# A change to a kernel

A Trainium2 kernel in raw Bass. Each change is traced through the code before it is run; then its result is given, and at the end why.

## The inputs

From the reference program:

~~~python
D_MODEL = 1024
BATCH = 1
SEQ = 512
DEPTH = 2
A_HEADS = 4
A_NOPE = 64
A_ROPE = 32
A_V = 64
Q_LORA = 192
KV_LORA = 128
ROPE_THETA = 10000.0
B_HEADS = 4
B_DIM = 64
DILATED_PATTERNS = ((128, 1), (512, 4), (2048, 16))
DIL_BLOCK = 128
C_HEADS = 4
C_DIM = 64
IDX_HEADS = 8
IDX_DIM = 32
IDX_TOPK_MAX = 256
D_HEADS = 4
D_QK = 32
D_V = 64
BRANCH_WIDTH = 256
MIX_WIDTH = 4 * BRANCH_WIDTH
NUM_BUCKETS = 32
MAX_DISTANCE = 2048
BIAS_HEADS = B_HEADS + C_HEADS + D_HEADS
Q_BLOCK = 128
NEG_INF = -1e30
EPS = 1e-6
SPLIT_SIZES = (
    Q_LORA, KV_LORA, A_ROPE, BRANCH_WIDTH,
    BRANCH_WIDTH, BRANCH_WIDTH, BRANCH_WIDTH, BRANCH_WIDTH,
    BRANCH_WIDTH, BRANCH_WIDTH, BRANCH_WIDTH, IDX_HEADS * IDX_DIM, IDX_DIM, IDX_HEADS, BRANCH_WIDTH,
    2 * D_HEADS * D_QK, 2 * D_HEADS * D_QK, D_HEADS * D_V, BRANCH_WIDTH,
)
IN_COLS = sum(SPLIT_SIZES)
kernel_name = "hybrid_mla_dilated_dsa_diff_parallel_heads"
_drawn_inputs = setup_inputs
def setup_inputs(seed: int = 0) -> dict:
    key = jax.random.key(seed)
    ks = jax.random.split(key, 12)
    nrm = jax.random.normal
    return {
        "x": nrm(ks[0], (BATCH, SEQ, D_MODEL), jnp.float32),
        "w_in": nrm(ks[1], (DEPTH, D_MODEL, IN_COLS), jnp.float32) * D_MODEL ** -0.5,
        "w_out": nrm(ks[2], (DEPTH, MIX_WIDTH, D_MODEL), jnp.float32) * MIX_WIDTH ** -0.5,
        "norm_pre": 1.0 + 0.05 * nrm(ks[3], (DEPTH, D_MODEL), jnp.float32),
        "norm_post": 1.0 + 0.05 * nrm(ks[4], (DEPTH, D_MODEL), jnp.float32),
        "mla_q_norm": 1.0 + 0.05 * nrm(ks[5], (DEPTH, Q_LORA), jnp.float32),
        "mla_kv_norm": 1.0 + 0.05 * nrm(ks[6], (DEPTH, KV_LORA), jnp.float32),
        "mla_w_uq": nrm(ks[7], (DEPTH, Q_LORA, A_HEADS * (A_NOPE + A_ROPE)), jnp.float32) * Q_LORA ** -0.5,
        "mla_w_ukv": nrm(ks[8], (DEPTH, KV_LORA, A_HEADS * (A_NOPE + A_V)), jnp.float32) * KV_LORA ** -0.5,
        "diff_lambda": 0.1 * nrm(ks[9], (DEPTH, 4, D_QK), jnp.float32),
        "diff_subln": 1.0 + 0.05 * nrm(ks[10], (DEPTH, D_V), jnp.float32),
        "rel_bias": 0.5 * nrm(ks[11], (NUM_BUCKETS, BIAS_HEADS), jnp.float32),
    }
def setup_inputs(seed=0):
    import zlib
    import numpy as np
    out = dict(_drawn_inputs(seed))
    spreads = {}
    factors = {'mla_q_norm': 3.823}
    for name, (base, spread) in spreads.items():
        noise = np.random.default_rng([zlib.crc32(name.encode()), seed]).standard_normal(out[name].shape)
        drawn = base * np.exp(spread * noise) if base else spread * noise
        out[name] = jnp.asarray(drawn.astype(out[name].dtype))
    for name, factor in factors.items():
        out[name] = (out[name] * factor).astype(out[name].dtype)
    return out
~~~

## The kernel

This version passes the check below. Parts that the changes do not touch are left out, as marked.

~~~python
from contextlib import ExitStack
import numpy as np
import concourse.bass as bass
from concourse import mybir
F32 = mybir.dt.float32
F32R = mybir.dt.float32r
ALU = mybir.AluOpType
ACT = mybir.ActivationFunctionType
AX_X = mybir.AxisListType.X
P = 128
DEPTH, SEQ, DM = 2, 512, 1024
NB = SEQ // P
KC = DM // P
HD = 64
HEADS = 4
A_QK, A_ROPE, QL, KVL = 96, 32, 192, 128
# ... lines 17 to 20 left out
EPS = 1e-6
# ... lines 22 to 52 left out
GO_W = DM // NGO
# ... lines 54 to 57 left out
SEL_BLOCKS = (3, 2, 1)
N_CONSTS = 12
TOPK_ROUNDS = 3 * TOPK // 8
BRANCHES = "DBCA"
# ... lines 62 to 71 stand in the diff
TOFF = [sum(P * (NB - k) for k in range(kb)) for kb in range(NB)]
HEAD_UNITS = [("u", 0), ("u", 1), ("unit", "cv", 0), ("u", 2), ("unit", "cv", 1), ("u", 3), ("unit", "cv", 2),
              ("unit", "cv", 3)]
FIRST_START = [("hmean", 0), ("hnorm", 0), ("u", 0), ("hmean", 1), ("half", 0), ("hnorm", 1), ("hmean", 2), ("u", 1),
               ("unit", "cv", 0), ("hnorm", 2), ("hmean", 3), ("half", 1), ("u", 2), ("unit", "cv", 1), ("hnorm", 3),
               ("half", 2), ("u", 3), ("unit", "cv", 2), ("half", 3), ("unit", "cv", 3)]
NEXT_START = [
# ... lines 79 to 81 left out
    [("u", 1), 3, ("hmean", 3), ("half", 0), ("unit", "cv", 0), ("half", 1), ("u", 2), ("hnorm", 3), ("unit", "cv", 1),
     ("half", 2), ("u", 3), ("unit", "cv", 2), ("half", 3), ("unit", "cv", 3)]
]
SCHEDULE = """
# ... lines 86 to 105 stand in the diff
    rounds = 0
    for words in SCHEDULE.replace("\n", ",").split(","):
        words = words.split()
        if not words:
            continue
        step = tuple(int(w) if w.isdigit() else w for w in words)
# ... lines 112 to 122 left out
        for tb in range(NB):
# ... lines 124 to 127 left out
SEQUENCE = sequence()
def units_of(step):
    k = step[0]
    if k == "u":
        return ["dve", "dve"]
    if k == "unit":
# ... lines 134 to 140 stand in the diff
    if k == "aup_head":
        return ["dve"]
    if k == "aup":
        return ["dve", "act"]
# ... lines 145 to 153 left out
UNIT_AT, UNIT_READER, UNIT_HIGH, UNIT_TURNED = {}, [], [], []
for _s in STEPS:
    UNIT_AT[_s] = len(UNIT_READER)
# ... lines 157 to 159 left out
NU = len(UNIT_READER)
def emptied(n, who):
    full, rest = divmod(n + 1, NU)
    return full * UNIT_READER.count(who) + UNIT_READER[:rest].count(who)
# ... lines 164 to 170 stand in the diff
NS_IDX = IDXH * (NB - 1)
NSJ = NB * sum(MAPS)
S_AT = [NB * sum(MAPS[:j]) for j in range(NJ + 1)]
NS = NS_IDX + NSJ
# ... lines 175 to 197 left out
    at = {("u", 2): [1], ("unit", "cv", 3): [2], ("y01",): [NGI + 3], ("y", 0): [NG]}
# ... lines 199 to 209 left out
def trunk(nc, x, w_in, w_out, norm_pre, norm_post, mla_q_norm, mla_kv_norm, mla_w_uq, mla_w_ukv,
# ... lines 211 to 217 left out
    with ExitStack() as ctx:
# ... lines 219 to 225 left out
        def at(name, room_name, shape, dt, skip=0):
            return nc.alloc_sbuf_tensor_at(name, shape, dt, offset=arena[room_name] + skip)
        KB = 1024
# ... lines 229 to 255 left out
        mix = at("mix", "uT", [P, 2, KC, SEQ], F32R)
        gate = at("gate", "gate", [P, KC, SEQ], F32)
        probs = [at(f"probs{i}", f"probs{i}", [P, PACK], F32) for i in range(4)]
        turned = [at(f"turned{i}", f"turned{i}", [P, PACK], F32) for i in range(2)]
# ... lines 260 to 267 left out
        staging = at("staging", "staging", [P, 2, 2, SEQ], F32R)
        tokq = [at(f"tokq{i}", "staging", [P, HEADS, A_QK], F32, skip=1536 * i) for i in range(2)]
        tokk = [at(f"tokk{i}", "staging", [P, HEADS, A_QK], F32, skip=3072 + 1536 * i) for i in range(2)]
        ropet = at("ropet", "staging", [P, HEADS, A_ROPE], F32, skip=6144)
# ... lines 272 to 282 stand in the diff
        mask = at("mask", "mask", [P, SEQ], F32)
        latq = at("latq", "latent", [P, 2, SEQ], F32)
        wuq = at("wuq", "wuq", [P, 2, HEADS * A_QK], F32)
        wukv = at("wukv", "wukv", [P, HEADS * P], F32)
# ... lines 287 to 298 left out
        wide = [at(f"wide{i}", "wide", [P, NB, 2, HD], F32, skip=2 * KB * i) for i in range(2)]
        tiny_at = [arena["small"]]
        def tiny(name, shape):
            n = (4 * int(np.prod(shape[1:])) + 31) // 32 * 32
            t = nc.alloc_sbuf_tensor_at(name, shape, F32, offset=tiny_at[0])
            tiny_at[0] += n
            assert tiny_at[0] <= top[0]
            return t
        ident = tiny("ident", [P, P])
# ... lines 308 to 310 left out
        best = tiny("best", [P, 8])
        negmax = tiny("negmax", [P, 4, 2, NB])
        sums = tiny("sums", [P, 4, 2, NB])
        inv = tiny("inv", [P, 4, 2, NB])
# ... lines 315 to 321 stand in the diff
        asum = tiny("asum", [P, 2, NB])
        lamdot = tiny("lamdot", [P, DEPTH, 2])
        neglam = tiny("neglam", [P, DEPTH])
        subln = tiny("subln", [P, DEPTH])
        gq = tiny("gq", [P, DEPTH, 2])
        gkv = tiny("gkv", [P, DEPTH])
        bank = ctx.enter_context(nc.psum_tensor("bank", [P, 8, 512], F32))
        WORK, SCORE, TURN, PV = 0, 2, 5, 7
        gspread = bank[:, TURN:TURN + 2, :].rearrange("p b c -> p (b c)")
        def unit_bank(n):
            l, i = divmod(n, NU)
            if UNIT_TURNED[i]:
                return SCORE + i % 2
            if i == NU - 1:
                return WORK + 1
            return WORK + (l * (NU - sum(UNIT_TURNED)) + i - sum(UNIT_TURNED[:i])) % 2
        def sem(name):
            return ctx.enter_context(nc.semaphore(name))
# ... lines 340 to 346 left out
        h_updated, h_stored = sem("h_updated"), sem("h_stored")
        gpre_loaded, gpost_loaded, a_loaded = sem("gpre_loaded"), sem("gpost_loaded"), sem("a_loaded")
        w_loaded = [sem(f"w_loaded{i}") for i in range(SLOTS)]
        w_high_done, w_low_done = sem("w_high_done"), sem("w_low_done")
        half_loaded, half_high, half_low = sem("half_loaded"), sem("half_high"), sem("half_low")
        grow_loaded, gspread_ready = sem("grow_loaded"), sem("gspread_ready")
        squares_summed, means_ready, roots_ready = sem("squares_summed"), sem("means_ready"), sem("roots_ready")
        u_ready = sem("u_ready")
        unit_ready, high_written = sem("unit_ready"), sem("high_written")
        emptied_by = {"act": sem("emptied_by_act"), "dve": sem("emptied_by_dve")}
        parts_stored = [sem(f"parts_stored{i}") for i in range(2)]
        stack_loaded = [sem(f"stack_loaded{i}") for i in range(len(STACKED))]
        scores_ready, relu_done, index_added = sem("scores_ready"), sem("relu_done"), sem("index_added")
        select_done, bias_ready = sem("select_done"), sem("bias_ready")
        shifted, exp_done, probs_ready = sem("shifted"), sem("exp_done"), sem("probs_ready")
        asum_stored, asum_loaded = sem("asum_stored"), sem("asum_loaded")
# ... lines 363 to 369 stand in the diff
        vector_step, lam_exp = sem("vector_step"), sem("lam_exp")
        out_stored = sem("out_stored")
        def wait_unit_emptied(eng, n):
            who = UNIT_READER[n % NU]
            eng.wait_ge(emptied_by[who], emptied(n, who))
        def wait_w_loaded(eng, g):
            eng.wait_ge(w_loaded[g % SLOTS], 16 * sum(len(GROUPS[i % NG][1]) if i % NG < NGI else 1
                                                      for i in range(g % SLOTS, g + 1, SLOTS)))
        def wait_w_used(eng, g):
            l, i = divmod(g, NG)
            if i < NGI:
                eng.wait_ge(unit_ready, l * NU + LAST_UNIT[i] + 1)
            else:
                eng.wait_ge(y_ready, y_count(l, i - NGI, NB - 1))
        def jobs_scored(l, j):
# ... lines 385 to 394 stand in the diff
        ctx.enter_context(nc.allow_non_contiguous_dma(reason="norm weights of a few hundred elements, turned"))
        block = ctx.enter_context(nc.Block())
        @block.sync
        def _(sp):
# ... lines 399 to 416 left out
            def spread(row, n):
# ... lines 418 to 543 left out
        def _(pool):
# ... lines 545 to 567 left out
            for l, step in SEQUENCE:
# ... lines 569 to 572 left out
                if step[0] == "fill":
# ... lines 574 to 579 left out
                    for q in range(1, NB):
                        ins = nc.gpsimd.tensor_tensor(buf[:, POFF[q]:POFF[q] + WID[q]],
# ... lines 582 to 585 left out
        def _(act):
# ... lines 587 to 622 left out
            for l, step in SEQUENCE:
# ... lines 624 to 628 left out
                if (l, step) in ((0, ("hnorm", 0)), (0, ("u", 0))):
                    half = int(kind == "u")
                    ks, w = slice(4 * half, 4 * half + 4), WIDTH[0]
                    act.wait_ge(w_loaded[0] if half else half_loaded, 16 * len(GROUPS[0][1]))
                    nc.scalar.activation(w_high[:, 0, ks, 0:w], w_raw[:, 0, ks, 0:w], ACT.Copy
                                         ).then_inc(w_high_done if half else half_high, 1)
# ... lines 635 to 638 left out
                if kind == "unit":
                    name, c = step[1:]
                    n = l * NU + UNIT_AT[step]
                    b = bank[:, unit_bank(n), :]
                    scale = {"qi": 1 / 16, "dq": DQK ** -0.5, "cqq": HD ** -0.5, "bq": HD ** -0.5}.get(name, 1.0)
                    if step[1:] in STACKED:
                        s = STACKED.index(step[1:])
# ... lines 646 to 652 stand in the diff
                        act.wait_ge(scores_ready, l * NS + NS_IDX + S_AT[4])
                    act.wait_ge(unit_ready, n + 1)
                    if name in ("cv", "dv", "bv"):
                        v = values[1] if name == "cv" else values[0]
                        if name == "cv":
                            nc.scalar.activation(wi[:, c, :], b[:, 256:264], ACT.Copy)
                        nc.scalar.activation(v[:, c, :], b[:, 0:256], ACT.Copy).then_inc(emptied_by["act"], 1)
                    elif step[1:] == ("cq", 0):
                        nc.scalar.activation(latq[:, 0, :], b, ACT.Copy).then_inc(emptied_by["act"], 1)
                    elif step[1:] == ("cq", 1):
                        nc.scalar.activation(latq[0:96, 1, :], b[0:96, :], ACT.Copy)
                        nc.scalar.activation(kidx[64:96, :], b[96:128, :], ACT.Copy)
                        nc.scalar.activation(kidx[0:32, :], b[96:128, :], ACT.Copy).then_inc(high_written, 1)
                    elif name == "ckv":
                        nc.scalar.activation(latkv[:], b, ACT.Copy).then_inc(emptied_by["act"], 1)
# ... lines 668 to 689 left out
                if kind == "scores":
                    j = step[1]
                    for i in range(step[2], step[3]):
# ... lines 693 to 695 left out
                        nc.scalar.activation(pr, pr, ACT.Exp, bias=negmax[:, j % 4, m, q:q + 1], scale=-1.0,
                                             accum_out=sums[:, j % 4, m, q:q + 1]).then_inc(exp_done, 1)
                if kind == "turn":
                    j, kb = step[1:]
                    jj = l * NJ + j
                    if kb == 0 and jj >= 2:
                        ll, before = divmod(jj - 2, NJ)
                        act.wait_ge(pv_ready, ll * NPV + PV_OF[before] + 1)
                    if kb == 0 and j == 0 and l > 0:
                        act.wait_ge(u_ready, (l + 1) * NB)
                    t = jj * NB + kb
                    w = P * (NB - kb)
# ... lines 708 to 723 stand in the diff
                    wait_unit_emptied(act, l * NU + UNIT_AT[("unit", "ckv", 0)])
                    nc.scalar.activation(sq[:, 0, :], latq[:, 0, :], ACT.Square)
                    nc.scalar.activation(sq[0:64, 1, :], latq[0:64, 1, :], ACT.Square)
                    nc.scalar.activation(sq[:, 2, :], latkv[:], ACT.Square).then_inc(lat_squared, 1)
                if kind == "asums":
                    n = l * NU + UNIT_AT[step]
                    act.wait_ge(unit_ready, n + 1)
                    nc.scalar.activation(arow[:], bank[:, unit_bank(n), :], ACT.Copy).then_inc(emptied_by["act"], 1)
                if kind == "aup":
# ... lines 733 to 735 left out
                    if tb == 0:
                        act.wait_ge(roots_ready, r + 1)
                        act.wait_ge(kr_ready, l + 1)
                        act.wait_ge(pv_ready, l * NPV + PV_OF[7] + 1)
# ... lines 740 to 772 left out
        def _(dve):
            steps = [0]
            def after(ins):
                steps[0] += 1
                ins.then_inc(vector_step, 1)
                dve.wait_ge(vector_step, steps[0])
# ... lines 779 to 786 left out
            def norm_h(l, tb):
                r = ROOT_AT[l, ("hmean", tb)]
                n = l * NU + UNIT_AT[("u", tb)]
                dve.wait_ge(roots_ready, r + 1)
# ... lines 791 to 795 left out
                if tb >= 2:
                    dve.wait_ge(unit_ready, l * NU + UNIT_AT[("u", tb - 2)] + 2)
# ... lines 798 to 800 left out
            def low_u(l, tb):
                for half in range(2):
                    n = l * NU + UNIT_AT[("u", tb)] + half
                    dve.wait_ge(high_written, highs(n))
# ... lines 805 to 810 stand in the diff
                after(nc.vector.tensor_tensor(lampr[:], pair[:, :, :, 0, :], pair[:, :, :, 1, :], ALU.mult))
                nc.vector.tensor_reduce(lamdot[:], lampr[:], AX_X, ALU.add).then_inc(lam_dots, 1)
            def lambdas():
                dve.wait_ge(lam_exp, 1)
# ... lines 815 to 824 left out
            def normalise(l, j):
                dve.wait_ge(exp_done, l * NSJ + S_AT[j + 1])
                bufs = probs_buffers(j)
                i = j % 4
                if MAPS[j] == 2:
# ... lines 830 to 835 stand in the diff
                                                             coef[:, i, q:q + 1], probs[bufs[0]][:, sl],
                                                             ALU.mult, ALU.add)
                    ins.then_inc(probs_ready, 1)
                else:
                    nc.vector.reciprocal(inv[:, i, 0], sums[:, i, 0]).then_inc(inv_ready, 1)
            for l, step in SEQUENCE:
# ... lines 842 to 848 left out
                if (l, step) in ((0, ("hnorm", 0)), (0, ("u", 0))):
                    half = int(kind == "u")
# ... lines 851 to 864 left out
                if kind == "unit" and UNIT_READER[UNIT_AT[step]] == "dve":
# ... lines 866 to 870 left out
                    if name == "cq":
                        ins = nc.vector.tensor_tensor(kidx[32:64, :], b[96:128, :], kidx[0:32, :].bitcast(F32),
                                                      ALU.subtract)
                    elif name[0] == "g":
                        k = 2 * "abcd".index(name[1]) + c
                        ins = nc.vector.scalar_tensor_tensor(gate[:, k, :], gate[:, k, :], 1.0, b, ALU.add, ALU.mult)
                    else:
# ... lines 878 to 883 left out
                        ins = nc.vector.scalar_tensor_tensor(lo, b, scale, hi.bitcast(F32), ALU.mult, ALU.subtract)
                    ins.then_inc(emptied_by["dve"], 1)
                if kind == "idx":
                    h = step[1]
                    for q in SEL_BLOCKS:
# ... lines 889 to 892 left out
                        before = mask[:, SEQ - WID[q]:SEQ] if h == 0 else row
# ... lines 894 to 907 left out
                if kind == "scores":
                    j = step[1]
                    br, h = JOBS[j]
# ... lines 911 to 914 left out
                    elif last_user(j) is not None:
                        dve.wait_ge(turn_ready, NB * (l * NJ + last_user(j) + 1))
# ... lines 917 to 925 left out
                                                       ).then_inc(shifted, 1)
                if kind == "norm":
                    normalise(l, step[1])
                if kind == "spread":
# ... lines 930 to 973 stand in the diff
                    dve.wait_ge(a_loaded, 48 * (l + 1))
                    nc.vector.tensor_scalar(wuq[:, 0, :], wuq[:, 0, :], gq[:, l, 0:1], A_QK ** -0.5, ALU.mult, ALU.mult)
                    nc.vector.tensor_scalar(wuq[0:QL - P, 1, :], wuq[0:QL - P, 1, :], gq[0:QL - P, l, 1:2],
                                            A_QK ** -0.5, ALU.mult, ALU.mult)
                    nc.vector.tensor_scalar(wukv[:], wukv[:], gkv[:, l:l + 1], None, ALU.mult).then_inc(a_folded, 1)
                    dve.wait_ge(asum_loaded, 32 * (l + 1))
                    after(nc.vector.tensor_scalar(means[:, r % 2, 0:4], asum[:, 0, :], 1.0 / QL, EPS, ALU.mult, ALU.add))
                    nc.vector.tensor_scalar(means[:, r % 2, 4:8], asum[:, 1, :], 1.0 / KVL, EPS, ALU.mult, ALU.add
                                            ).then_inc(means_ready, 1)
                    dve.wait_ge(unit_ready, n + 1)
# ... lines 984 to 991 left out
                if kind == "aup":
# ... lines 993 to 1009 left out
                    nc.vector.tensor_tensor(rot, rot, ropet[:], ALU.add).then_inc(tokq_ready, 1)
                if kind == "mix":
                    k = step[1]
                    dve.wait_ge(mix_high, l * KC + MIX_ORDER.index(k) + 1)
                    nc.vector.tensor_tensor(mix[:, 1, k, :], gate[:, k, :], mix[:, 0, k, :].bitcast(F32),
                                            ALU.subtract).then_inc(mix_low, 1)
                if kind == "y":
                    tb = step[1]
# ... lines 1018 to 1025 stand in the diff
                    r = ROOT_AT[l, ("y", tb)]
                    if tb == 0:
                        dve.wait_ge(gpost_loaded, 16 * (l + 1))
                    nc.vector.tensor_tensor(yg[:, tb, :], bank[:, 2 * tb:2 * tb + 2, :].rearrange("p b c -> p (b c)"),
                                            gpost[:], ALU.mult).then_inc(y_emptied, 1)
                    dve.wait_ge(roots_ready, r + 1)
                    dve.wait_ge(y_emptied, l * NB + tb + 1)
                    dve.wait_ge(h_loaded[tb], 16 * (l + 2))
                    nc.vector.scalar_tensor_tensor(hX[:, tb, :], yg[:, tb, :], roots[:, r, 0:1], hX[:, tb, :],
                                                   ALU.mult, ALU.add).then_inc(h_updated, 1)
        @block.tensor
        def _(pe):
            def work_bank(n):
                before = n - 1
# ... lines 1040 to 1044 left out
            def score_bank(l, i):
                n = l * NS + i
                if n >= 3:
                    ll, ii = divmod(n - 3, NS)
# ... lines 1049 to 1053 left out
            def turn_in(l, tb):
# ... lines 1055 to 1058 left out
                for half in range(2):
                    b = work_bank(n + half)
                    for k in range(4):
                        c = (4 * half + k) * P
                        ins = nc.tensor.transpose(b[:, k * P:(k + 1) * P], u[tb % 2][:, c:c + P], ident[:])
# ... lines 1064 to 1068 left out
            def output(l, c, tb, first=0, last=KC):
# ... lines 1070 to 1074 left out
                for i in range(first, last):
# ... lines 1076 to 1078 left out
                    ins = three(b, mix[:, 0, k, ts], mix[:, 1, k, ts], w_high[:, s, k, 0:GO_W],
# ... lines 1080 to 1084 left out
            for half in range(2):
                ins = nc.tensor.matmul(bank[:, TURN + half, :], ones_row[:], grow[:, 512 * half:512 * (half + 1)],
# ... lines 1087 to 1089 left out
            for l, step in SEQUENCE:
# ... lines 1091 to 1114 left out
                if kind == "unit":
# ... lines 1116 to 1124 left out
                    for k in range(4 if name == "cv" else 0, KC):
# ... lines 1126 to 1129 left out
                        else:
                            cs = slice(c * P, (c + 1) * P)
                            ins = three(b, w_high[:, s, k, cs], w_low[:, s, k, cs], uT[:, 0, k, :], uT[:, 1, k, :],
# ... lines 1133 to 1148 left out
                if kind == "scores":
                    j = step[1]
                    br, h = JOBS[j]
# ... lines 1152 to 1158 left out
                    for i in range(step[2], step[3]):
# ... lines 1160 to 1162 left out
                        if br == "D":
                            st = dqk[h // 2]
                            pair = 2 * (h % 2) + m
                            ins = nc.tensor.matmul(b, st[0:96, 0, pair, qs], st[0:96, 1, pair, ks],
                                                   start=True, stop=True)
                        elif br == "A":
                            ins = nc.tensor.matmul(b, aqk[0:A_QK, 0, h, qs], aqk[0:A_QK, 1, h, ks],
                                                   start=True, stop=True)
                        else:
                            qk = cqk if br == "C" else bqk
                            rows = slice(HD * (h % 2), HD * (h % 2) + HD)
                            ins = three(b, qk[rows, 0, 0, h // 2, qs], qk[rows, 0, 1, h // 2, qs],
                                        qk[rows, 1, 0, h // 2, ks], qk[rows, 1, 1, h // 2, ks], True, True)
                        ins.then_inc(scores_ready, 1)
                if kind == "turn":
                    j, kb = step[1:]
# ... lines 1179 to 1188 left out
                    for q in range(kb, NB):
                        if kb == 0 and JOBS[j][0] != "D":
                            pe.wait_ge(exp_done, l * NSJ + S_AT[j] + q + 1)
                        ins = nc.tensor.transpose(bank[:, TURN + t % 2, (q - kb) * P:(q - kb + 1) * P],
                                                  buf[:, POFF[q] + kb * P:POFF[q] + (kb + 1) * P], ident[:])
                    ins.then_inc(turn_ready, 1)
                if kind == "pv":
                    i = step[1]
                    j = PV_JOBS[i][0]
                    br, h = JOBS[j]
                    v = values[1] if br == "C" else values[0]
# ... lines 1200 to 1237 stand in the diff
                                                  wide[step[1] % 2][:, q].rearrange("p h d -> p (h d)"), ident[:])
                    ins.then_inc(unit_ready, 1)
                if kind == "asums":
                    n = l * NU + UNIT_AT[step]
                    pe.wait_ge(lat_squared, l + 1)
# ... lines 1243 to 1245 left out
                    nc.tensor.matmul(b[0:HD, :], ones[0:QL - P, :], sq[0:QL - P, 1, :], start=False, stop=True
                                     ).then_inc(unit_ready, 1)
                if kind == "aup_head":
# ... lines 1249 to 1251 left out
                    for tb in range(NB):
                        ins = nc.tensor.transpose(b[:, tb * A_ROPE:(tb + 1) * A_ROPE],
# ... lines 1254 to 1266 left out
                if kind == "aturn":
                    tb = step[1]
                    n = l * NU + UNIT_AT[step]
                    for i, tok in enumerate((tokq, tokk)):
# ... lines 1271 to 1275 left out
                        for h in range(HEADS):
                            ins = nc.tensor.transpose(b[0:A_QK, h * P:(h + 1) * P], tok[tb % 2][:, h, :], ident[:])
# ... lines 1278 to 1318 left out
    inv = (np.float32(10000.0) ** (-np.arange(0, A_ROPE, 2, dtype=np.float32) / np.float32(A_ROPE))).astype(np.float32)
# ... lines 1320 to 1338 left out
~~~

## The check

Each version is built for the chip and then run in the instruction-level simulator with its race detector on. The run must end, and the outputs must be finite and agree with the reference within bounds. A version can fail by a data race, a semaphore race, a deadlock, NaN or inf, wrong values, a read of memory that it has not written, or a refusal by the build. The simulator fills memory that was never written with NaN and refuses most reads of bytes that still belong to an earlier tile.

## Change 1, to the kernel above

~~~diff
--- before.py
+++ after.py
@@ -62,10 +62,10 @@
 JOBS = [(b, h) for b in BRANCHES for h in range(HEADS)]
 NJ = len(JOBS)
 MAPS = [2 if b == "D" else 1 for b, _ in JOBS]
-PV_JOBS = [(j,) for j in range(HEADS)] + [(j, j + 1) for j in range(HEADS, NJ, 2)]
+PV_JOBS = [(j, j + 1) for j in range(0, NJ, 2)]
 PV_OF = {j: i for i, jobs in enumerate(PV_JOBS) for j in jobs}
 NPV = len(PV_JOBS)
-NWIDE = NPV - HEADS
+NPD = HEADS // 2
 WID = [P * (q + 1) for q in range(NB)]
 POFF = [P * q * (q + 1) // 2 for q in range(NB)]
 PACK = POFF[-1] + WID[-1]
@@ -86,20 +86,20 @@
     unit cq 0, unit cq 1, unit qi 0, unit qi 1, unit dq 0, idx 0, unit dq 1, idx 1, unit dv 0, idx 2, unit dv 1, idx 3, unit dv 2, idx 4, unit dv 3, idx 5, unit dk 0, idx 6, idx 7, topk 1, unit dk 1, topk 3, unit gd 0
     scores 0 0 2, topk 4, unit gd 1, scores 0 2 5, topk 2, unit gb 0, scores 0 5 7, scores 0 7 8, norm 0, unit gb 1, turn 0 0
     scores 1 0 1, scores 1 1 4, topk 2, turn 0 1, unit ckv 0, topk 1, scores 1 4 7, turn 0 2, turn 0 3, scores 1 7 8, topk 2
-    scores 2 0 2, norm 1, unit bq 0, scores 2 2 3, topk 1, unit bq 1, turn 1 0, turn 1 1, scores 2 3 6, pv 0, scores 2 6 8, norm 2, turn 1 2, turn 1 3, unit bk 0, turn 2 0, turn 2 1
-    scores 3 0 1, scores 3 1 4, turn 2 2, topk 4, unit bk 1, scores 3 4 6, pv 1, scores 3 6 8, turn 2 3, dsquares 0, norm 3, dscale 0, squares_a
-    scores 4 0 3, unit cqq 0, turn 3 0, dnorm 0, scores 4 3 4, topk 5, turn 3 1, pv 2, unit cqq 1, turn 3 2
-    scores 5 0 2, turn 3 3, topk 1, unit ck 0, turn 4 0, norm 4, turn 4 1, topk 1, scores 5 2 4, topk 1, turn 4 2, turn 4 3, topk 1, pv 3, topk 1, topk 1, topk 1, unit ck 1, topk 1
-    scores 6 0 1, unit bv 0, topk 1, unit bv 1, unit bv 2, norm 5, dsquares 1, scores 6 1 4, dscale 1, topk 1, turn 5 0, turn 5 1, asums, topk 1, topk 2, unit bv 3, topk 1, topk 1, topk 1, wide 4, dnorm 1
-    scores 7 0 3, topk 1, topk 2, turn 5 2, fill 8, norm 6, turn 5 3, topk 1, unit gc 0, fill 9, topk 3, scores 7 3 4, unit gc 1, norm 7, turn 6 0, fill 10, spread 4, fill 11, pv 4, turn 6 1, turn 6 2
-    scores 8 0 2, turn 6 3, turn 7 0, scores 8 2 4, wide 5, turn 7 1, unit ga 0, aload, turn 7 2, turn 7 3, spread 5, pv 5
+    scores 2 0 2, norm 1, unit bq 0, scores 2 2 3, topk 1, unit bq 1, turn 1 0, turn 1 1, scores 2 3 6, turn 1 2, turn 1 3, scores 2 6 8, norm 2, pv 0, unit bk 0, turn 2 0, turn 2 1, dsum 0
+    scores 3 0 1, scores 3 1 4, turn 2 2, topk 4, unit bk 1, scores 3 4 6, scores 3 6 8, turn 2 3, wide 0, norm 3, squares_a
+    scores 4 0 3, unit cqq 0, turn 3 0, spread 0, scores 4 3 4, topk 5, turn 3 1, unit cqq 1, turn 3 2
+    scores 5 0 2, turn 3 3, topk 1, pv 1, unit ck 0, turn 4 0, norm 4, turn 4 1, topk 1, scores 5 2 4, topk 1, dsum 1, turn 4 2, turn 4 3, topk 1, topk 1, topk 1, wide 1, topk 1, unit ck 1, topk 1
+    scores 6 0 1, unit bv 0, topk 1, unit bv 1, unit bv 2, norm 5, spread 1, scores 6 1 4, topk 1, turn 5 0, turn 5 1, asums, topk 1, topk 2, unit bv 3, topk 1, topk 1, topk 1, wide 2
+    scores 7 0 3, topk 1, topk 2, turn 5 2, fill 8, norm 6, turn 5 3, topk 1, unit gc 0, fill 9, topk 3, scores 7 3 4, unit gc 1, norm 7, turn 6 0, fill 10, spread 2, fill 11, pv 2, turn 6 1, turn 6 2
+    scores 8 0 2, turn 6 3, turn 7 0, scores 8 2 4, wide 3, turn 7 1, unit ga 0, aload, turn 7 2, turn 7 3, spread 3, pv 3
     scores 9 0 1, turn 8 0, turn 8 1, norm 8, aup_head, unit ga 1, mix 6, turn 8 2, scores 9 1 4, aup 0, turn 8 3, aup 1, turn 9 0, norm 9
-    scores 10 0 1, turn 9 1, aturn 0, wide 6, scores 10 1 4, aup 2
-    scores 11 0 1, turn 9 2, scores 11 1 4, norm 10, spread 6, turn 9 3, aturn 1, pv 6, aup 3, turn 10 0, aturn 2, turn 10 1, turn 10 2, mix 7, norm 11, turn 10 3, aturn 3, turn 11 0, turn 11 1, wide 7
+    scores 10 0 1, turn 9 1, aturn 0, wide 4, scores 10 1 4, aup 2
+    scores 11 0 1, turn 9 2, scores 11 1 4, norm 10, spread 4, turn 9 3, aturn 1, pv 4, aup 3, turn 10 0, aturn 2, turn 10 1, turn 10 2, mix 7, norm 11, turn 10 3, aturn 3, turn 11 0, turn 11 1, wide 5
     scores 12 0 2, scores 12 2 4
-    scores 13 0 2, spread 7, turn 11 2, turn 11 3, scores 13 2 4, norm 12, mix 3, pv 7, mix 2, turn 12 0, turn 12 1, turn 12 2, norm 13, turn 12 3, turn 13 0
-    scores 14 0 2, turn 13 1, wide 8, turn 13 2, scores 14 2 4
-    scores 15 0 1, norm 14, mix 4, mix 5, turn 13 3, scores 15 1 4, spread 8, norm 15, turn 14 0, pv 8, ya 0, wide 9, turn 14 1, turn 14 2, turn 14 3, turn 15 0, turn 15 1, spread 9, turn 15 2, turn 15 3, ya 2, pv 9, mix 0, mix 1, ya 1
+    scores 13 0 2, spread 5, turn 11 2, turn 11 3, scores 13 2 4, norm 12, mix 3, pv 5, mix 2, turn 12 0, turn 12 1, turn 12 2, norm 13, turn 12 3, turn 13 0
+    scores 14 0 2, turn 13 1, wide 6, turn 13 2, scores 14 2 4
+    scores 15 0 1, norm 14, mix 4, mix 5, turn 13 3, scores 15 1 4, spread 6, norm 15, turn 14 0, pv 6, ya 0, wide 7, turn 14 1, turn 14 2, turn 14 3, turn 15 0, turn 15 1, spread 7, turn 15 2, turn 15 3, ya 2, pv 7, mix 0, mix 1, ya 1
 """
 def layer_steps():
     st = list(HEAD_UNITS)
@@ -134,7 +134,7 @@
         if step[1] in ("cv", "dv", "bv", "ckv"):
             return ["act"]
         return ["act"] if step[1:] == ("cq", 0) else ["dve"]
-    if k in ("dnorm", "spread"):
+    if k in ("dsum", "spread"):
         return ["dve"]
     if k == "asums":
         return ["act"]
@@ -164,7 +164,7 @@
 def highs(n):
     full, rest = divmod(n + 1, NU)
     return full * UNIT_HIGH.count(True) + UNIT_HIGH[:rest].count(True)
-ROOTS = [(l, s) for l, s in SEQUENCE if s[0] in ("hmean", "dsquares", "aup_head", "y")]
+ROOTS = [(l, s) for l, s in SEQUENCE if s[0] in ("hmean", "dsum", "aup_head", "y")]
 ROOT_AT = {r: i for i, r in enumerate(ROOTS)}
 def y_count(l, c, tb):
     return l * NGO * NB + (c * NB + tb + 1 if c < 2 else 2 * NB + 2 * tb + c - 1)
@@ -272,11 +272,10 @@
         kr = at("kr", "staging", [P, NB, A_ROPE], F32, skip=6656)
         kr2 = at("kr2", "staging", [P, NB, A_ROPE], F32, skip=7168)
         krx = at("krx", "staging", [P, NB, A_ROPE], F32, skip=7680)
-        odsq = at("odsq", "staging", [P, NB, 2, HD], F32)
+        dsq = at("dsq", "staging", [P, SEQ], F32)
         sq = at("sq", "sq", [P, 3, SEQ], F32)
         arow = at("arow", "sq", [P, SEQ], F32)
         ones = at("ones", "sq", [P, HD], F32, skip=6 * KB)
-        od = at("od", "staging", [P, NB, 2, HD], F32, skip=2 * KB)
         select = at("select", "select", [P, PACK - P], F32)
         kidx = at("kidx", "kidx", [P, SEQ], F32R)
         strips = at("strips", "strips", [P, HEADS, SEQ], F32)
@@ -315,7 +314,9 @@
         coef = tiny("coef", [P, 4, NB])
         sumsq = tiny("sumsq", [P, NB])
         ysq = tiny("ysq", [P, NB, 2])
-        dsum = tiny("dsum", [P, 2 * NB])
+        desq = tiny("desq", [P, HEADS, NB])
+        ysum = tiny("ysum", [P, 1])
+        pairs = tiny("pairs", [P, 2])
         means = tiny("means", [P, 2, 8])
         roots = tiny("roots", [P, len(ROOTS), 8])
         minus_half = tiny("minus_half", [P, 8])
@@ -363,7 +364,7 @@
         inv_ready, wide_ready = sem("inv_ready"), sem("wide_ready")
         turn_ready, turn_emptied = sem("turn_ready"), sem("turn_emptied")
         pv_ready, pv_emptied = sem("pv_ready"), sem("pv_emptied")
-        od_ready, a_folded, lat_squared = sem("od_ready"), sem("a_folded"), sem("lat_squared")
+        d_squared, a_folded, lat_squared = sem("d_squared"), sem("a_folded"), sem("lat_squared")
         tokq_ready, kr_ready = sem("tokq_ready"), sem("kr_ready")
         mix_high, mix_low = sem("mix_high"), sem("mix_low")
         y_ready, y_squared, y_emptied = sem("y_ready"), sem("y_squared"), sem("y_emptied")
@@ -385,10 +386,10 @@
             return l * NSJ + S_AT[j + 1]
         def gate_of(i):
             br, h = JOBS[PV_JOBS[i][0]]
-            return 2 * "ABC".index(br) + h // 2
+            return 2 * "ABCD".index(br) + h // 2
         def wait_gated(eng, l, k):
             if k >= 6:
-                eng.wait_ge(emptied_by["dve"], emptied(l * NU + UNIT_AT[("dnorm", k - 6)], "dve"))
+                wait_unit_emptied(eng, l * NU + UNIT_AT[("spread", k - 6)])
             else:
                 j = {2: 5, 3: 7, 4: 9, 5: 11, 0: 13, 1: 15}[k]
                 eng.wait_ge(pv_emptied, l * NPV + PV_OF[j] + 1)
@@ -646,7 +647,7 @@
                         if s >= 2:
                             act.wait_ge(parts_stored[s % 2], 16 * (3 * l + s // 2))
                     if name in ("bv",):
-                        act.wait_ge(pv_ready, l * NPV + HEADS)
+                        act.wait_ge(pv_ready, l * NPV + NPD)
                     if name in ("bq", "bk"):
                         act.wait_ge(scores_ready, l * NS + NS_IDX + S_AT[2])
                     if name in ("cqq", "ck"):
@@ -708,16 +709,30 @@
                     act.wait_ge(turn_ready, t + 1)
                     nc.scalar.activation(turned[j % 2][:, TOFF[kb]:TOFF[kb] + w], bank[:, TURN + t % 2, 0:w],
                                          ACT.Copy).then_inc(turn_emptied, 1)
+                if kind == "pv" and step[1] < NPD:
+                    i = step[1]
+                    if l * NPD + i > 0:
+                        ll, before = divmod(l * NPD + i - 1, NPD)
+                        act.wait_ge(unit_ready, ll * NU + UNIT_AT[("dsum", before)] + 1)
+                    act.wait_ge(pv_ready, l * NPV + i + 1)
+                    nc.scalar.activation(dsq[:], bank[:, PV, :], ACT.Square).then_inc(d_squared, 1)
                 if kind == "wide":
                     i = step[1]
                     j = PV_JOBS[i][0]
-                    act.wait_ge(inv_ready, l * (NJ - HEADS) + j - HEADS + 2)
-                    if l * NWIDE + i - HEADS >= 2:
-                        ll, before = divmod(l * NWIDE + i - HEADS - 2, NWIDE)
-                        act.wait_ge(unit_ready, ll * NU + UNIT_AT[("spread", before + HEADS)] + 1)
-                    nc.scalar.activation(wide[i % 2][:].rearrange("p q h d -> p h q d"),
-                                         inv[:, j % 4:j % 4 + 2, 0, :].unsqueeze(3).to_broadcast([P, 2, NB, HD]),
-                                         ACT.Copy).then_inc(wide_ready, 1)
+                    if l * NPV + i >= 2:
+                        ll, before = divmod(l * NPV + i - 2, NPV)
+                        act.wait_ge(unit_ready, ll * NU + UNIT_AT[("spread", before)] + 1)
+                    if i < NPD:
+                        r = ROOT_AT[l, ("dsum", i)]
+                        act.wait_ge(roots_ready, r + 1)
+                        nc.scalar.activation(wide[i % 2][:].rearrange("p q h d -> p (q h) d"),
+                                             roots[:, r, :].unsqueeze(2).to_broadcast([P, 2 * NB, HD]),
+                                             ACT.Copy).then_inc(wide_ready, 1)
+                    else:
+                        act.wait_ge(inv_ready, l * (NJ - HEADS) + j - HEADS + 2)
+                        nc.scalar.activation(wide[i % 2][:].rearrange("p q h d -> p h q d"),
+                                             inv[:, j % 4:j % 4 + 2, 0, :].unsqueeze(3).to_broadcast([P, 2, NB, HD]),
+                                             ACT.Copy).then_inc(wide_ready, 1)
                 if kind == "squares_a":
                     if l > 0:
                         act.wait_ge(asum_stored, 32 * l)
@@ -805,6 +820,9 @@
                     ks, ts = slice(4 * half, 4 * half + 4), slice(tb * P, (tb + 1) * P)
                     nc.vector.tensor_tensor(uT[:, 1, ks, ts], bank[:, unit_bank(n), :].rearrange("p (k t) -> p k t", k=4),
                                             uT[:, 0, ks, ts].bitcast(F32), ALU.subtract).then_inc(emptied_by["dve"], 1)
+            for half in range(2):
+                for h in range(2):
+                    nc.vector.memset(pairs[HD * half:HD * (half + 1), h:h + 1], float(h == half))
             after(nc.vector.memset(means[:], 1.0))
             def lambda_dots():
                 pair = lamin[:].rearrange("p l (e t) d -> p l e t d", t=2)
@@ -830,6 +848,8 @@
                     after(nc.vector.reciprocal(inv[:, i], sums[:, i]))
                     after(nc.vector.scalar_tensor_tensor(coef[:, i], inv[:, i, 1], neglam[:, l:l + 1], sums[:, i, 0],
                                                          ALU.mult, ALU.mult))
+                    nc.vector.scalar_tensor_tensor(desq[:, j, :], sums[:, i, 0], EPS, sums[:, i, 0],
+                                                   ALU.mult, ALU.mult)
                     for q in range(NB):
                         sl = slice(POFF[q], POFF[q] + WID[q])
                         ins = nc.vector.scalar_tensor_tensor(probs[bufs[0]][:, sl], probs[bufs[1]][:, sl],
@@ -930,44 +950,33 @@
                     n = l * NU + UNIT_AT[step]
                     k = gate_of(step[1])
                     wait_unit_emptied(dve, l * NU + UNIT_AT[("unit", "g" + "abcd"[k // 2], k % 2)])
+                    if step[1] < NPD:
+                        dve.wait_ge(pv_emptied, l * NPV + step[1] + 1)
                     dve.wait_ge(unit_ready, n + 1)
                     nc.vector.tensor_tensor(gate[:, k, :], bank[:, unit_bank(n), :], gate[:, k, :], ALU.mult
                                             ).then_inc(emptied_by["dve"], 1)
                 if kind == "pv":
-                    j = PV_JOBS[step[1]][0]
-                    br, h = JOBS[j]
-                    dve.wait_ge(pv_ready, l * NPV + step[1] + 1)
-                    if br == "D":
-                        if h % 2 == 0 and (h > 0 or l > 0):
-                            dve.wait_ge(unit_ready, (l if h else l - 1) * NU + UNIT_AT[("dnorm", 0 if h else 1)] + 1)
-                        nc.vector.tensor_tensor(od[:, :, h % 2, :],
-                                                bank[:, PV, 0:NB * HD].rearrange("p (t d) -> p t d", d=HD),
-                                                inv[:, j % 4, 0, :].unsqueeze(2).to_broadcast([P, NB, HD]),
-                                                ALU.mult).then_inc(pv_emptied, 1)
+                    k = gate_of(step[1])
+                    if step[1] < NPD:
+                        wait_unit_emptied(dve, l * NU + UNIT_AT[("unit", "gd", k % 2)])
+                        dve.wait_ge(pv_ready, l * NPV + step[1] + 1)
+                        nc.vector.scalar_tensor_tensor(gate[:, k, :], bank[:, PV, :], subln[:, l:l + 1],
+                                                       gate[:, k, :], ALU.mult, ALU.mult).then_inc(pv_emptied, 1)
                     else:
-                        k = gate_of(step[1])
+                        dve.wait_ge(pv_ready, l * NPV + step[1] + 1)
                         wait_unit_emptied(dve, l * NU + UNIT_AT[("spread", step[1])])
                         nc.vector.scalar_tensor_tensor(gate[:, k, :], bank[:, PV, :], 0.5, gate[:, k, :],
                                                        ALU.mult, ALU.mult).then_inc(pv_emptied, 1)
-                if kind == "dsquares":
+                if kind == "dsum":
+                    i = step[1]
+                    n = l * NU + UNIT_AT[step]
                     r = ROOT_AT[l, step]
-                    dve.wait_ge(pv_emptied, l * NPV + 2 * step[1] + 2)
-                    after(nc.vector.tensor_tensor(odsq[:], od[:], od[:], ALU.mult))
-                    after(nc.vector.tensor_reduce(dsum[:].rearrange("p (t h) -> p t h", h=2), odsq[:], AX_X, ALU.add))
-                    nc.vector.tensor_scalar(means[:, r % 2, :], dsum[:], 1.0 / HD, EPS, ALU.mult, ALU.add
-                                            ).then_inc(means_ready, 1)
-                if kind == "dscale":
-                    r = ROOT_AT[l, ("dsquares", step[1])]
-                    dve.wait_ge(roots_ready, r + 1)
-                    nc.vector.tensor_tensor(od[:], od[:],
-                                            roots[:, r, :].rearrange("p (t h) -> p t h", h=2).unsqueeze(3)
-                                            .to_broadcast([P, NB, 2, HD]), ALU.mult).then_inc(od_ready, 1)
-                if kind == "dnorm":
-                    n = l * NU + UNIT_AT[step]
-                    k = 6 + step[1]
                     dve.wait_ge(unit_ready, n + 1)
-                    nc.vector.scalar_tensor_tensor(gate[:, k, :], bank[:, unit_bank(n), :], subln[:, l:l + 1],
-                                                   gate[:, k, :], ALU.mult, ALU.mult).then_inc(emptied_by["dve"], 1)
+                    nc.vector.scalar_tensor_tensor(means[:, r % 2, :].rearrange("p (t h) -> p t h", h=2),
+                                                   bank[:, unit_bank(n), 0:2 * NB].rearrange("p (t h) -> p t h", h=2),
+                                                   1.0 / HD, desq[:, 2 * i:2 * i + 2, :].rearrange("p h t -> p t h"),
+                                                   ALU.mult, ALU.add).then_inc(means_ready, 1)
+                    nc.vector.tensor_copy(ysum[:], bank[:, unit_bank(n), 0:1]).then_inc(emptied_by["dve"], 1)
                 if kind == "aup_head":
                     n = l * NU + UNIT_AT[step]
                     r = ROOT_AT[l, ("aup_head",)]
@@ -1018,8 +1027,8 @@
                     r = ROOT_AT[l, step]
                     dve.wait_ge(y_squared, (l + 1) * NB + l * NB + tb + 1)
                     dve.wait_ge(roots_ready, r - 1)
-                    after(nc.vector.tensor_tensor(dsum[:, 0:1], ysq[:, tb, 0:1], ysq[:, tb, 1:2], ALU.add))
-                    nc.vector.tensor_scalar(means[:, r % 2, 0:1], dsum[:, 0:1], 1.0 / DM, EPS,
+                    after(nc.vector.tensor_tensor(ysum[:], ysq[:, tb, 0:1], ysq[:, tb, 1:2], ALU.add))
+                    nc.vector.tensor_scalar(means[:, r % 2, 0:1], ysum[:], 1.0 / DM, EPS,
                                             ALU.mult, ALU.add).then_inc(means_ready, 1)
                 if kind == "hupdate":
                     tb = step[1]
@@ -1200,38 +1209,33 @@
                     pe.wait_ge(turn_emptied, (l * NJ + PV_JOBS[i][-1] + 1) * NB)
                     if l * NPV + i > 0:
                         pe.wait_ge(pv_emptied, l * NPV + i)
+                    if i == 0 and l > 0:
+                        pe.wait_ge(d_squared, l * NPD)
+                    if 0 < i <= NPD:
+                        pe.wait_ge(d_squared, l * NPD + i)
                     if h == 0:
                         ready = {"D": ("unit", "dv", NB - 1), "C": ("unit", "cv", NB - 1),
                                  "B": ("unit", "bv", NB - 1), "A": ("aup", NB - 1)}[br]
                         wait_unit_emptied(pe, l * NU + UNIT_AT[ready] + int(br == "A"))
-                    if br == "D":
-                        hs = slice(HD * h, HD * (h + 1))
-                        tr = turned[j % 2]
-                        for q in range(NB):
-                            for kb in range(q + 1):
-                                a = TOFF[kb] + (q - kb) * P
-                                ins = nc.tensor.matmul(bank[:, PV, HD * q:HD * (q + 1)], tr[:, a:a + P], v[:, kb, hs],
-                                                       start=kb == 0, stop=kb == q)
-                    else:
-                        for kb in range(NB):
-                            for half in range(2):
-                                hs = slice(HD * (h + half), HD * (h + half + 1))
-                                tr = turned[(j + half) % 2]
-                                ins = nc.tensor.matmul(bank[HD * half:HD * (half + 1), PV, kb * P:SEQ], v[:, kb, hs],
-                                                       tr[:, TOFF[kb]:TOFF[kb] + P * (NB - kb)],
-                                                       start=kb == 0, stop=kb == NB - 1)
+                    for kb in range(NB):
+                        for half in range(2):
+                            hs = slice(HD * (h + half), HD * (h + half + 1))
+                            tr = turned[(j + half) % 2]
+                            ins = nc.tensor.matmul(bank[HD * half:HD * (half + 1), PV, kb * P:SEQ], v[:, kb, hs],
+                                                   tr[:, TOFF[kb]:TOFF[kb] + P * (NB - kb)],
+                                                   start=kb == 0, stop=kb == NB - 1)
                     ins.then_inc(pv_ready, 1)
-                if kind == "dnorm":
-                    n = l * NU + UNIT_AT[step]
-                    pe.wait_ge(od_ready, 2 * l + step[1] + 1)
+                if kind == "dsum":
+                    n = l * NU + UNIT_AT[step]
+                    pe.wait_ge(d_squared, l * NPD + step[1] + 1)
                     b = work_bank(n)
-                    for tb in range(NB):
-                        ins = nc.tensor.transpose(b[:, tb * P:(tb + 1) * P],
-                                                  od[:, tb].rearrange("p h d -> p (h d)"), ident[:])
+                    for q in range(NB):
+                        ins = nc.tensor.matmul(b[:, 2 * q:2 * q + 2], dsq[:, q * P:(q + 1) * P], pairs[:],
+                                               start=True, stop=True)
                     ins.then_inc(unit_ready, 1)
                 if kind == "spread":
                     n = l * NU + UNIT_AT[step]
-                    pe.wait_ge(wide_ready, l * NWIDE + step[1] - HEADS + 1)
+                    pe.wait_ge(wide_ready, l * NPV + step[1] + 1)
                     b = work_bank(n)
                     for q in range(NB):
                         ins = nc.tensor.transpose(b[:, q * P:(q + 1) * P],
~~~

### Trace

1. Hunks in order.
- Constants: `PV_JOBS` becomes 8 pairs, `NPV` = 8, `NPD` = 2, `NWIDE` goes.
- `SCHEDULE`: `dsum 0/1`, `wide 0/1`, `spread 0/1` come in, `dsquares/dscale/dnorm` go, and the old indices 4..9 become 2..7.
- `units_of`, `ROOTS`: `dsum` takes a "dve" unit and a root.
- SBUF: `dsq` [P,512] at "staging" offset 0 replaces `odsq`/`od`; tiny `desq`, `ysum`, `pairs` replace `dsum`.
- `d_squared` replaces `od_ready`; `gate_of` takes D; `wait_gated` waits on `spread k-6`.
- ACT: the `bv` wait changes; a new Square reads bank PV (7) into `dsq`; `wide` reads `roots` for i < 2.
- DVE: `pairs` memsets; `desq` write in `normalise`; new `pv` read of bank 7 for D; `dsum` reads a work bank twice; `ysum`.
- PE: `d_squared` waits; paired matmuls for every branch; `dsum` matmuls; `wide_ready` count.

2. Indices. JOBS 0..3 are D, so pv 0 = (0,1) and pv 1 = (2,3). `gate_of(0)` = 2·3+0 = 6 and `gate_of(1)` = 7, matching `k - 6` in `wait_gated`. `PV_OF[5]`=2, `PV_OF[7]`=3, `PV_OF[15]`=7, consistent with the renumbered steps. The `bv` wait `pv_ready >= l*8+2` covers both D pairs that read `values[0]`. `wide_ready` now rises 8 times a layer, and spread i waits for `l*8+i+1`. The counts agree.

3. Order of turn and pv on PE. pv 0 waits `turn_emptied >= (0+1+1)*4 = 8`. `turn 1 3` precedes `pv 0` in the schedule. ACT `turn 2 0` waits `pv_ready >= PV_OF[0]+1 = 1`, and pv 0 stands before `turn 2 0`. `turn 3 0` needs `PV_OF[1]+1 = 1`, already met. `turn 4 0` needs `PV_OF[2]+1 = 2`, and `pv 1` stands after `turn 3 3` and before `turn 4 0`. No cycle arises here.

4. PE writes to bank 7 for D. half 0 goes to partitions 0..63, half 1 to 64..127, each with `start=kb == 0`. The Trainium skill, "PSUM — Partial Sum Buffer", states that a first matmul clears the bits only in the quadrants it writes, so the two groups are independent. At kb=0 columns 0..511 are written, at kb=3 columns 384..511. All of bank 7 is written before `pv_ready` rises.

5. Who reads bank 7 after pv 0, layer 0?
- ACT: `act.wait_ge(pv_ready, l * NPV + i + 1)` gives ≥ 1, then `activation(dsq[:], bank[:, PV, :], ACT.Square)`. The earlier `unit_ready` wait is skipped because `l*NPD+i` = 0.
- DVE: `wait_unit_emptied(dve, ... ("unit","gd",0))`, met long before, then `dve.wait_ge(pv_ready, 1)`, then `scalar_tensor_tensor(gate[:, k, :], bank[:, PV, :], subln..., gate...)`.

Does anything order the two reads? The DVE branch has no wait on `d_squared`; that semaphore is waited on only by PE. The ACT branch has no wait on `pv_emptied`. An indirect order would have to come from earlier steps on either queue. The preceding steps are `scores 2 6 8` and `norm 2`. DVE's `norm 2` waits `exp_done`, which ACT raises just before reaching its pv step, and that covers no later ACT instruction. Both engines are released by the same increment of `pv_ready` and read all 128 partitions × 512 columns of bank 7.

The same skill page states that two different engines on one bank × quadrant at once raise `PSUM_COLLISION`, a ScalarE read against a VectorE read included. The pair is unordered in pv 0 and pv 1 of both layers (`pv_ready` 1, 2, 9, 10). In its `pv` step the old code had DVE as the only reader of that bank. This is a PSUM bank conflict that no printed line closes.

6. PE overwrite of bank 7. pv 1 waits `pv_emptied >= 1` and `d_squared >= 1`; pv 2 waits `pv_emptied >= 2` and `d_squared >= 2`; layer 1 pv 0 waits `pv_emptied >= 8` and `d_squared >= 2`. Both readers are finished before each rewrite, so this side is closed.

7. `dsq`. ACT writes it, PE `dsum i` reads it after `d_squared >= l*2+i+1`. The rewrite at pv 1 waits `unit_ready` of `dsum 0`, and layer 1's pv 0 waits that of layer 0's `dsum 1`.

`dsq` is staging bytes 0..2047, inside `staging[:, 0]` (each slot is 2·512·4 = 4096 bytes). The old `odsq` lay on the same bytes and was written by DVE, which also writes the low parts of stacked units; now ACT writes there. Is the last DMA out of the staging slot finished? The printed `parts_stored` wait guards only stacked units with s ≥ 2, and the STACKED list and the stores are left out, so this is undecided. The same holds for `tokq[0]` (bytes 0..1535) against PE's `dsum 1` read, since the `aup` lines are partly left out; `dsum 1` stands many PE steps before `aup 0`.

8. `pairs`. Four one-column memsets on partitions 0..63 and 64..127 write all of [128,2]. They are followed on DVE by `after(memset(means))`. PE reads `pairs` at `dsum 0`, after its pv 0, which sits behind DVE-signalled waits for earlier units. The order is transitive. The matmul has `dsq` [128,128] stationary and `pairs` [128,2] moving, both F32, output [128,2]. Each matmul starts and stops its own group, so clearing bits loses no data.

9. `desq`. It is written in `normalise(j)` for j = 0..3 from `sums`, after the `exp_done` wait. It carries no increment of its own. `dsum 0` reads `desq[:, 0:2]` on DVE many instructions later, with `after()` waits of `norm 2` in between. ACT's rewrite of `sums[:, j%4]` at job j+4 follows `shifted`, raised later by DVE. The arithmetic holds: o·rsqrt(mean(o²)+EPS·s²) equals the normalised form for o/s. The `dsum` layout (t h) matches `wide`'s "(q h)". One PSUM tensor input per DVE instruction is respected.

10. `means[:, r%2]` in `dsum`. No `roots_ready >= r-1` wait is printed, while the `y` step has one. For `dsum 0`, r-2 is `hmean 2`, whose `hnorm` waited on `roots_ready` on DVE. For `dsum 1`, r-2 is `hmean 3`, likewise. `aup_head` reuses `dsum 0`'s slot; DVE `spread 0` waits for a unit that follows `wide 0`, which follows `roots_ready`. All three are covered.

11. `gate[:, 6]`. DVE pv 0 follows the `gd 0` unit wait; `spread 0` waits `pv_emptied >= 1`; `mix 6` waits for `spread 0`. `ysum` is written by `tensor_copy` in `dsum` and much later in `y`, with waits in between. The removed `od_ready` wait and the removed `dnorm` wait of DVE's `pv` step guarded only `od`, which is gone. The tiny space grows by about 96 bytes.

12. Weighing. The unordered ACT and DVE reads of bank 7 in step 5 exist on every schedule, first at pv 0 of layer 0, and rest on printed lines. The staging overlap of step 7 is only possible and would be a race of the same kind at the same step. Whether the detector counts a read against a read by two engines as a bank conflict is not stated by the Trainium skill, which states the rule for the chip; that is the remaining room for a pass. The forecast is a PSUM bank conflict on bank 7.

Verdict before the run: it fails with a data race (chance of passing: 22 in 100).

### Result

The version failed with a data race.

~~~text
PsumBankConflict: PSUM bank conflict (core 0): Activation READ(bank) and the earlier DVE READ(bank) both use PSUM bank 7, partitions 0-31, and nothing orders them: the earlier instruction is DVE instruction #171 and engine Activation is only synchronized with DVE instructions through #163.
Prior Instruction I-2452 : DVE TensorScalarPtr wait:S[pv_ready]>=1 out=[dt.float32@gate_54_set+3072:[[4096, 128], [1, 512]]] in=[dt.float32@bank_set+3584:[[4096, 128], [1, 512]], dt.float32@subln_126_set:[[2, 128], [1, 1]], dt.float32@gate_54_set+3072:[[4096, 128], [1, 512]]] op0=AluOpType.mult reverse0=False op1=AluOpType.mult reverse1=False apply_transpose=False is_tensor_scalar_addr=False is_scalar_tensor_tensor=True is_tensor_tensor_scan=False negate_second_output=False  update:S[pv_emptied]++1
Current Instruction I-1020 : ACT Activation wait:S[pv_ready]>=1 out=[dt.float32@dsq_80_set:[[512, 128], [1, 512]]] in=[dt.float32@bank_set+3584:[[4096, 128], [1, 512]], 0, 1, 0] func=ActivationFunctionType.Square  update:S[d_squared]++1
~~~

## Trying a fix

Step 5 found it. I-1020 is the ACT `Square` and I-2452 the DVE gate product, both released by `pv_ready` at 1 on bank 7; DVE instruction #171 lies beyond #163. DVE should wait for `d_squared`, which already counts each ACT read.

~~~diff
--- before.py
+++ after.py
@@ -960,4 +960,5 @@
                     if step[1] < NPD:
                         wait_unit_emptied(dve, l * NU + UNIT_AT[("unit", "gd", k % 2)])
+                        dve.wait_ge(d_squared, l * NPD + step[1] + 1)
                         dve.wait_ge(pv_ready, l * NPV + step[1] + 1)
                         nc.vector.scalar_tensor_tensor(gate[:, k, :], bank[:, PV, :], subln[:, l:l + 1],
~~~

The wait counts 1, 2, 3 and 4 over the four D pairs, so each DVE read follows the completed ACT read. PE fills bank 7 first, and ACT's step needs only earlier work, so no cycle forms. The next `d_squared` increment follows `pv_emptied`. No space is added. The main remaining risk is a hidden fault in the `dsq` staging overlap or in the new arithmetic; a pass is likelier. Chance of passing: 77 in 100.

The patched version passed the check.

The run confirms that the DVE wait on `d_squared` closes the conflict; the patched version was not run on a chip. It cures the fault: the ACT read now comes before the DVE read. Given up is only the overlap of these two reads. The added wait makes DVE's own `pv_ready` wait in that branch and the `d_squared` waits of PE's `pv` step redundant. The `d_squared` wait of PE's `dsum` step still has to guard the read of `dsq`. No other printed place needs mending.

## Why change 1 failed

The rule comes from the Trainium skill, "PSUM — Partial Sum Buffer": two engines may not access one bank and quadrant at once, a ScalarE read against a VectorE read included. Before the change, DVE's `pv_ready` wait was enough, because the printed `pv` step had no ACT reader.

A chip could be harmed too (not run): by that page, overlapping reads raise `PSUM_COLLISION` and mostly return wrong data.

The trace in hindsight. Step 5 decided it, and it holds.

The message settles step 12's doubt: the detector counts a read against a read by two engines. The staging overlap of `dsq` in step 7 stands unchanged in the patched version and was not reported there.

Some claims rested on left-out lines. Step 5's remark that DVE was the only reader of that bank is shown only for the `pv` step. Step 7's remark that DVE writes the low parts of stacked units into staging is only partly printed. Step 10's r-2 values hold for layer 0; the root order of layer 1 is not fully printed.

To carry over. When a change adds a second engine reading a PSUM bank, check that the two reads are ordered wherever they share a quadrant, for instance by a wait of one reader on the other's completion increment. If both wait only on the producer's semaphore and nothing else orders them, the reads can overlap and collide.
